# A change to a kernel

A Trainium2 kernel in raw Bass. Each change is traced through the code before it is run; then its result is given, and at the end why.

## The inputs

From the reference program:

~~~python
D_MODEL = 2048
BATCH = 1
SEQ = 256
DEPTH = 1
GRID_W = 64
N_META = 16
EPS = 1e-6
NEG_INF = -1e30
NA_HEADS = 8
NA_HEAD_DIM = 128
NA_WIN_ROWS = 8
NA_WIN_COLS = 16
NA_COL_BLOCK = 16
NA_KEY_COLS = NA_COL_BLOCK + NA_WIN_COLS
MLA_HEADS = 8
MLA_Q_RANK = 512
MLA_KV_RANK = 256
MLA_NOPE_DIM = 128
MLA_ROPE_DIM = 64
MLA_V_DIM = 128
MLA_QK_DIM = MLA_NOPE_DIM + MLA_ROPE_DIM
ROPE_THETA = 10000.0
Q_BLOCK = 128
D_FF = 5632
CONV_W = 3
NA_WIDTH = NA_HEADS * NA_HEAD_DIM
MLA_WIDTH = MLA_HEADS * MLA_V_DIM
D_MIX = NA_WIDTH + MLA_WIDTH
IN_COLS = 3 * NA_WIDTH + MLA_Q_RANK + MLA_KV_RANK + MLA_ROPE_DIM
IN_SPLITS = [NA_WIDTH, 2 * NA_WIDTH, 3 * NA_WIDTH, 3 * NA_WIDTH + MLA_Q_RANK, 3 * NA_WIDTH + MLA_Q_RANK + MLA_KV_RANK]
HEAD_DIM = 128
MOBA_HEADS = 8
MOBA_BLOCK = 256
MOBA_TOPK = 3
MOBA_Q_CHUNK = 32
SB_HEADS = 8
SB_Q_BLOCK = 128
POOL_WINDOWS = (2, 4, 8, 16)
POOL_GROUPS = len(POOL_WINDOWS)
POOL_GROUP = 256
POOL_WIDTH = POOL_GROUP * POOL_GROUPS
N_BRANCH = 3
def setup_inputs(seed=0):
    out = dict(first_inputs(seed))
    for name, value in second_inputs(seed + 1).items():
        if name != "x":
            out[name + "_2"] = value
    return out
def setup_inputs(seed=0):
    import zlib
    import numpy as np
    out = dict(_drawn_inputs(seed))
    spreads = {}
    factors = {'conv_b': 8.0,
     'norm_mix_2': 6.208,
     'norm_ffn_2': 17.829,
     'pool_scale_2': 8.0,
     'norm_final_2': 7.919,
     'rel_bias_2': 4.884}
    for name, (base, spread) in spreads.items():
        noise = np.random.default_rng([zlib.crc32(name.encode()), seed]).standard_normal(out[name].shape)
        drawn = base * np.exp(spread * noise) if base else spread * noise
        out[name] = __import__('jax').numpy.asarray(drawn.astype(out[name].dtype))
    for name, factor in factors.items():
        out[name] = (out[name] * factor).astype(out[name].dtype)
    return out
~~~

## The kernel

This version passes the check below. Parts that the changes do not touch are left out, as marked.

~~~python
from contextlib import ExitStack
import numpy as np
import concourse.bass as bass
from concourse import mybir
F32 = mybir.dt.float32
F32R = mybir.dt.float32r
ACT = mybir.ActivationFunctionType
ALU = mybir.AluOpType
AX_X = mybir.AxisListType.X
P = 128
D = 2048
DB = D // P
META = 16
SEQ = 256
L = META + SEQ
Q0 = META - 2
NQ = L - Q0
QT = 3
QR = NQ // QT
KR = -(-L // 3)
KR2 = L - 2 * KR
LN_EXP = "natural_log_exp_and_others"
HEADS = 8
# ... lines 24 to 27 left out
GRID = 64
ROWS = SEQ // GRID
RPR, RPW = 15, 2 * GRID - 1
ROPE = 64
CQB, CKVB = 4, 2
MLA_QK = 192
# ... lines 34 to 36 left out
GC = 512
# ... lines 38 to 40 left out
CD = DB // 2
CF = FFB // 2
CH = HEADS // 2
VEC_SIZES = dict(mix_g=DB, ffn_g=DB, conv_w=3 * FFB, conv_b=FFB, cq_g=CQB, ckv_g=CKVB, na_q_g=1,
                 na_k_g=1, q_nope_g=1, q_rope_g=1, k_nope_g=1, k_rope_g=1, out_g=DB, mix2_g=DB,
                 ffn2_g=DB, final_g=DB, pool_scale=HEADS)
VEC = {name: sum(list(VEC_SIZES.values())[:i]) for i, name in enumerate(VEC_SIZES)}
NVEC = sum(VEC_SIZES.values())
class At:
    def __init__(self, n=0, g=0):
        self.n, self.g = n, g
    def past(self, chunks, groups):
        return At(self.n + chunks, self.g + groups)
class Turn:
    def __init__(self, at, i, chunks, groups):
        assert chunks % RING == 0
        self.first, self.i, self.chunks, self.groups = at, i, chunks, groups
def chunks_behind(at, j=0):
    return at.n + j if isinstance(at, At) else at.i * at.chunks + (at.first.n + j)
def groups_behind(at, per, j=0):
    return at.g * per + j if isinstance(at, At) else at.i * (at.groups * per) + (at.first.g * per + j)
def shifted(at, chunks, groups):
    if isinstance(at, At):
        return at.past(chunks, groups)
    return Turn(at.first.past(chunks, groups), at.i, at.chunks, at.groups)
# ... lines 66 to 71 left out
def build(nc, hT, wts, vecs, ident, ones, tril, triu, rot, cos_sin, rp, meta_b, na_mask, relT, onehot,
# ... lines 73 to 75 left out
    with ExitStack() as ctx:
        def sb(name, shape, dt=F32):
            return ctx.enter_context(nc.sbuf_tensor(name, shape, dt))
        def sem(name):
            return ctx.enter_context(nc.semaphore(name))
        h = sb("h", [P, DB, L])
        xh = sb("xh", [P, DB, L], F32R)
        xl = sb("xl", [P, DB, L], F32R)
# ... lines 84 to 86 left out
        vec = sb("vec", [P, NVEC])
        ident_s = sb("ident_s", [P, P])
        ones_s = sb("ones_s", [P, P])
        rstd = sb("rstd", [P, L])
        rs_a = sb("rs_a", [P, L])
# ... lines 92 to 99 stand in the diff
        BIG = 90496
        arena = (nc.sbuf_usable_end - BIG) // 32 * 32
        assert nc.sbuf_base <= arena
        def at(name, offset, shape, dt=F32):
            return nc.alloc_sbuf_tensor_at(name, shape, dt, offset=arena + offset)
        qkv = at("qkv", 0, [P, 3 * HEADS, L])
        mixah = at("mixah", 0, [P, HEADS, L], F32R)
        mixal = at("mixal", 8704, [P, HEADS, L], F32R)
# ... lines 108 to 110 left out
        knope = at("knope", 47872, [P, HEADS, L])
        vmla = at("vmla", 56576, [P, HEADS, L])
        qnope = at("qnope", 65280, [P, HEADS, L])
        mixbh = at("mixbh", 65280, [P, HEADS, L], F32R)
        mixbl = at("mixbl", 47872, [P, HEADS, L], F32R)
        T0 = 73984
        sq2 = at("sq2", T0, [P, 2, L])
        qn = at("qn", T0 + 2176, [P, L])
        kn = at("kn", T0 + 3264, [P, L])
        qr = at("qr", T0 + 4352, [ROPE, L])
        kr = at("kr", T0 + 5440, [ROPE, L])
        vc = at("vc", T0 + 6528, [P, L])
        vt = at("vt", T0 + 7616, [P, 3, P])
        sx = at("sx", T0 + 9152, [P, 3, L])
        pt = at("pt", T0 + 12416, [P, 3, NQ])
# ... lines 126 to 132 stand in the diff
        relT_s = at("relT_s", T0 + 6144, [BUCKETS, HEADS])
        bias = at("bias", 26112, [P, 3, L])
        mask_s = at("mask_s", 29376, [P, 3, L])
# ... lines 136 to 161 left out
        acc = ctx.enter_context(nc.psum_tensor("acc", [P, 4, 512], F32))
        aux = ctx.enter_context(nc.psum_tensor("aux", [P, 4, 512], F32))
        cos_s, sin_s, kpe, kpe_sq = (tab[:, k, :] for k in range(4))
# ... lines 165 to 169 left out
        bank_free = sem("bank_free")
# ... lines 171 to 175 left out
        ss_ready, ss_sum, rs_ready = sem("ss_ready"), sem("ss_sum"), sem("rs_ready")
# ... lines 177 to 180 left out
        bias_landed, bias_masked, bias_free = sem("bias_landed"), sem("bias_masked"), sem("bias_free")
        dist_landed, dist_sum, dist_ready, dist_stored = (
            sem("dist_landed"), sem("dist_sum"), sem("dist_ready"), sem("dist_stored"))
        mask_landed, tables_landed = sem("mask_landed"), sem("tables_landed")
        pool_step, pool_ready = sem("pool_step"), sem("pool_ready")
# ... lines 186 to 203 stand in the diff
        AT_KVUP = AT_QUP.past(6, 4)
        AT_QKV = AT_KVUP.past(4, 4)
        AT_OUTB = AT_QKV.past(6 * CD, 6)
# ... lines 207 to 222 left out
        def flat(ap):
            return ap.rearrange("p e n -> p (e n)")
# ... lines 225 to 308 left out
        def _(act):
            def high_part(at, j):
                j += AHEAD
                act.wait_ge(raw_landed[slot_of(at, j)], loads_of_slot(at, j) * 16)
                if not (isinstance(at, At) and at.n + j < RING):
                    act.wait_ge(chunk_used, chunks_behind(at, j - RING + 1))
                act.activation(whi[:, slot_of(at, j), :], raw[:, slot_of(at, j), :], ACT.Copy).then_inc(hi_ready, 1)
# ... lines 316 to 318 left out
            def inv_rms(dst, src, n_features, wait, wait_n, done):
                act.wait_ge(wait, wait_n)
                act.activation(dst, src, ACT.Ln, scale=1.0 / n_features, bias=eps_s[:, 0:1])
                act.drain()
                act.activation(dst, dst, ACT.Exp, scale=-0.5).then_inc(done, 1)
            def residual(at, b0, gain, cols, dst_cols, chunks, first=0):
                high_parts(at, chunks, first)
                for ob in range(4):
                    act.wait_ge(bank_free, groups_behind(at, 4, 4 + ob + 1))
                    if gain is not None:
                        act.activation(xh[:, bass.ds(b0 + ob, 1), dst_cols], h[:, bass.ds(b0 + ob, 1), cols],
                                       ACT.Copy, scale=vec[:, bass.ds(b0 + (VEC[gain] + ob), 1)])\
                            .then_inc(xh_ready, 1)
                n = cols.stop - cols.start
# ... lines 333 to 363 stand in the diff
            high_parts(At(-AHEAD, 0), AHEAD)
            for q in range(4):
# ... lines 366 to 371 left out
                act.activation(quad_b[:, :, :], h[:, 4 * q:4 * q + 4, :], ACT.Square).then_inc(sq_ready, 1)
# ... lines 373 to 375 left out
            def latent(at, k0, blocks, gain):
                act.wait_ge(bank_free, groups_behind(at, 4, 4 + 4))
# ... lines 378 to 380 left out
            latent(AT_CQ, 0, CQB, VEC["cq_g"]).then_inc(lat_hi, 1)
# ... lines 382 to 387 left out
            act.activation(kpe_sq, kpe, ACT.Square).then_inc(lat_hi, 1)
            for g, c in enumerate((2, 2, 1, 1)):
                high_parts(AT_QUP.past(sum((2, 2, 1, 1)[:g]), g), c)
            inv_rms(rs_b[:], aux[:, 3, 0:L], CKVB * P, lat_sum, 2, lat_rs)
            for g in range(4):
# ... lines 393 to 436 stand in the diff
            with act.Fori(1, 4) as i:
                residual(Turn(AT_OUTA, i, CH, 1), i * 4, "ffn_g", slice(Q0, L), slice(Q0, L), CH)
# ... lines 439 to 442 left out
            def ffn(start, turn0, k, before_silu):
                def turn(at, i, first):
# ... lines 445 to 447 left out
                    act.activation(quad_b[:, :, 0:SEQ], quad_b[:, :, 0:SEQ], ACT.Silu).then_inc(silu_out, 1)
                    high_parts(shifted(at, CD, 1), CD, before_silu)
                    act.wait_ge(bank_free, groups_behind(at, 4, 4 + 8))
                    act.activation(acth[:, bass.ds(i * 4, 4), :], quad_a[:, :, 0:SEQ], ACT.Copy).then_inc(act_hi, 1)
# ... lines 452 to 543 left out
        def _(dve):
            def low_part(at, j):
                j += AHEAD
                dve.wait_ge(hi_ready, chunks_behind(at, j + 1))
                dve.tensor_tensor(wlo[:, slot_of(at, j), :], raw[:, slot_of(at, j), :],
                                  whi[:, slot_of(at, j), :].bitcast(F32), ALU.subtract).then_inc(lo_ready, 1)
# ... lines 550 to 557 left out
            def times_rms(at, chunks, dst, cols, scale=None, rows=P):
                scale = rstd if scale is None else scale
                n = cols.stop - cols.start
                for ob in range(4):
                    wait_block(at, chunks, ob)
                    dve.tensor_tensor(dst(ob), acc[0:rows, ob, 0:n], scale[0:rows, cols], ALU.mult)\
                        .then_inc(bank_free, 1)
# ... lines 565 to 570 left out
            def residual(at, b0, chunks, gain, cols, dst_cols, xh0, sq0, scale=None, first=0):
                low_parts(at, chunks, first)
                n = cols.stop - cols.start
                for ob in range(4):
                    wait_block(at, chunks, ob)
                    src = acc[:, ob, 0:n]
                    if scale is not None:
                        dve.tensor_tensor(quad_a[:, ob, 0:n], src, scale[:, 0:n], ALU.mult)
                        dve.drain()
                        src = quad_a[:, ob, 0:n]
                    hb = flat(h[:, bass.ds(b0 + ob, 1), cols])
                    dve.tensor_tensor(hb, src, hb, ALU.add).then_inc(bank_free, 1)
# ... lines 583 to 593 left out
                add_squares(n).then_inc(x_ready, 1)
            def scaled_scores(a, hd, bias=None, bias_ready=None):
# ... lines 596 to 628 stand in the diff
            dve.sem_inc(bank_free, 4)
            dve.sem_inc(eps_ready, 1)
            for a in (MLA, NA, MOBA):
                dve.sem_inc(a.s["done"], 1)
# ... lines 633 to 643 left out
            dve.wait_ge(rs_ready, 1)
# ... lines 645 to 677 left out
            dve.drain()
            dve.tensor_tensor(kpe, kpe, kpe_g, ALU.add)
            for g in range(4):
                at = AT_KVUP.past(g, g)
                low_parts(at, 1)
                if g == 0:
                    dve.wait_ge(lat_rs, 2)
# ... lines 685 to 754 stand in the diff
                         lambda b: i * 4 + (DB + b), i + 5, rs_a)
            dve.memset(quad_a[:, :, NQ:NQ + 1], 0.0)
            def ffn(start, turn0, k, conv):
                c0 = Q0 if conv else META
                nt = L - c0
                def turn(at, i):
                    low_parts(at, CD)
                    dve.wait_ge(rs_ready, k)
                    times_rms(at, CD, lambda ob: (quad_a if conv else quad_b)[:, ob, 0:nt], slice(c0, L))
                    dve.drain()
                    if conv:
                        for tap in range(3):
                            low_part(shifted(at, CD, 1), tap)
                            if tap:
                                dve.drain()
# ... lines 770 to 906 left out
        def _(pe):
            def chunk(at, j, chunks, x_hi, x_lo, n, blocks=4, width=P, row=GC, per_chunk=2):
                slot = slot_of(at, j)
                pe.wait_ge(lo_ready, chunks_behind(at, j + 1))
                for ob in range(blocks):
                    if j == 0:
                        pe.wait_ge(bank_free, groups_behind(at, 4, ob + 1))
                    w = ROPE if blocks < 4 and ob == blocks - 1 else width
                    dst = acc[0:w, ob, 0:n]
                    for t in range(per_chunk):
                        c = t * row + ob * width
                        hi, lo = whi[:, slot, c:c + w], wlo[:, slot, c:c + w]
                        kt = j * per_chunk + t
                        pe.matmul(dst, hi, x_hi(kt), start=kt == 0, stop=False)
                        pe.matmul(dst, hi, x_lo(kt), start=False, stop=False)
                        last = pe.matmul(dst, lo, x_hi(kt), start=False, stop=kt == chunks * per_chunk - 1)
                    if j == chunks - 1 and ob < blocks - 1:
                        last.then_inc(block_done, 1 if ob < blocks - 2 else 5 - blocks)
                last.then_inc(chunk_used, 1)
            def group(at, chunks, *args, waits={}, **kwargs):
                for j in range(chunks):
# ... lines 928 to 936 stand in the diff
                        pe.wait_ge(x_ready, x0 + j // 2 + 1)
                    chunk(at, j, CD, x_hi, x_lo, n)
                    if j == CD - 2:
                        token_sums(x_ready, x0 + 4)
            def transpose_probabilities(a, hd):
# ... lines 942 to 948 stand in the diff
                pe.wait_ge(a.s["ptc"], hd + 1)
# ... lines 950 to 956 stand in the diff
                for kt, k, nk in tiles:
                    last = pe.transpose(aux[0:nk, 3, kt * P:kt * P + P], src[:, k:k + nk], ident_s[:])
                return last
            def x1(t):
                return lambda kt: t[:, kt, :]
            def x2(t):
                return lambda kt: t[:, kt, 0:SEQ]
            def xq(t):
                return lambda kt: t[:, kt, 0:NQ]
# ... lines 966 to 972 left out
            for j in range(CD):
                chunk(AT_CKV, j, CD, x1(xh), x1(xl), L, blocks=3)
                if j == 3:
                    pe.wait_ge(lat_hi, 1)
                    pe.wait_ge(rs_ready, 1)
# ... lines 978 to 990 left out
            pe.matmul(aux[0:ROPE, 2, 0:L], rot_s[:], kpe_g, start=True, stop=True).then_inc(kpe_rot, 1)
            pe.wait_ge(lat_ready, 2)
            for g in range(4):
# ... lines 994 to 1050 stand in the diff
            def ffn(start, c0, c1, n, x0):
                def turn(at, first):
                    xs = (lambda kt: xh[:, kt, c0:c0 + n], lambda kt: xl[:, kt, c0:c0 + n], n)
# ... lines 1054 to 1144 left out
def _chunks(w, c0, c1, rows=2, width=GC):
    part = w[:, c0:c1]
    if c1 - c0 < width:
        part = np.concatenate([part, np.zeros((w.shape[0], width - (c1 - c0)), w.dtype)], axis=1)
    n = w.shape[0] // (rows * P)
    return part.reshape(n, rows, P, width).transpose(0, 2, 1, 3).reshape(n, P, rows * width)
def _layout(inputs):
# ... lines 1152 to 1155 left out
    def groups(w, lo=0, hi=None):
        for c in range(lo, w.shape[1] if hi is None else hi, GC):
            stream.append(_chunks(w, c, c + GC))
    w_in = one["w_in"]
    q_cols = 3 * HEADS * P
# ... lines 1161 to 1164 left out
    rope_cols = q_up[:, :, P:].reshape(-1, HEADS * ROPE)
    for c in range(0, HEADS * ROPE, 4 * ROPE):
        stream.append(_chunks(rope_cols, c, c + 4 * ROPE, rows=4, width=4 * ROPE))
# ... lines 1168 to 1174 stand in the diff
        groups(one["w_gate"], c, c + GC)
        groups(one["w_up"], c, c + GC)
# ... lines 1177 to 1206 left out
        na_q_g=column(f["na_q_g"][0]), na_k_g=column(f["na_k_g"][0]),
        q_nope_g=column(f["mla_q_g"][0, :P]), q_rope_g=column(f["mla_q_g"][0, P:], ROPE),
        k_nope_g=column(f["mla_k_g"][0, :P]), k_rope_g=column(f["mla_k_g"][0, P:], ROPE),
        out_g=np.concatenate([_blocks(f["na_out_g"], HEADS), _blocks(f["mla_out_g"], HEADS)], axis=1),
# ... lines 1211 to 1217 left out
    rows = np.zeros((HEADS, RPR, RPW), rpb.dtype)
# ... lines 1219 to 1225 left out
    half = ROPE // 2
    rot = np.zeros((ROPE, ROPE), f4)
# ... lines 1228 to 1268 left out
~~~

## The check

Each version is built for the chip and then run in the instruction-level simulator with its race detector on. The run must end, and the outputs must be finite and agree with the reference within bounds. A version can fail by a data race, a semaphore race, a deadlock, NaN or inf, wrong values, a read of memory that it has not written, or a refusal by the build. The simulator fills memory that was never written with NaN and refuses most reads of bytes that still belong to an earlier tile.

## Change 1, to the kernel above

~~~diff
--- before.py
+++ after.py
@@ -92,8 +92,8 @@
         rs_b = sb("rs_b", [P, L])
         ss = sb("ss", [P, L])
         small = sb("small", [P, 4, 3])
-        quad_a = sb("quad_a", [P, 4, L])
-        quad_b = sb("quad_b", [P, 4, L])
+        quads = sb("quads", [P, 2, 4, L])
+        quad_a, quad_b = quads[:, 0], quads[:, 1]
         eps_s = sb("eps_s", [P, 1])
         rot_s = sb("rot_s", [ROPE, ROPE])
         tab = sb("tab", [ROPE, 4, L])
@@ -126,7 +126,19 @@
         sqr = at("sqr", T0 + 12416, [ROPE, L])
         qg = at("qg", T0 + 13504, [ROPE, L])
         osq = at("osq", T0 + 14592, [P, NQ])
+        oq = at("oq", T0, [P, 4, NQ])
         mq = at("mq", T0, [P, 3, SEQ])
+        sq2_na = at("sq2_na", 32640, [P, 2, L])
+        qn_na = at("qn_na", 34816, [P, L])
+        kn_na = at("kn_na", 35904, [P, L])
+        vc_na = at("vc_na", 36992, [P, L])
+        osq_na = at("osq_na", 38080, [P, NQ])
+        spare = quads[:].rearrange("p a e n -> p (a e n)")
+        sx_na = spare[:, 0:3 * L].rearrange("p (t n) -> p t n", t=3)
+        pt_na = spare[:, 3 * L:3 * (L + NQ)].rearrange("p (t n) -> p t n", t=3)
+        vt_na = spare[:, 3 * (L + NQ):3 * (L + NQ + P)].rearrange("p (t n) -> p t n", t=3)
+        small_na = spare[:, 3 * (L + NQ + P):3 * (L + NQ + P) + 12].rearrange("p (k t) -> p k t", k=4)
+        ss_na = rs_a
         dist = quad_a[0:HEADS].rearrange("p e n -> p (e n)")[:, 0:DISTS + 1]
         onehot_s = at("onehot_s", T0 + 2048, [BUCKETS, DISTS + 1])
         neg_s = at("neg_s", T0 + 4096, [HEADS, DISTS + 1])
@@ -186,18 +198,19 @@
         yb_hi, gate_out = sem("yb_hi"), sem("gate_out")
         m_sum, m_hi, m_ready = sem("m_sum"), sem("m_hi"), sem("m_ready")
         out_ready, stored = sem("out_ready"), sem("stored")
-        STEPS = ("sq", "sums", "rs", "qk", "vtp", "vt", "scores", "sx", "exp", "p", "pt", "ptc", "ptd", "pv", "out", "done")
+        STEPS = ("sq", "vc", "sums", "rot", "rs", "qk", "vtp", "vt", "scores", "sx", "exp", "p", "pt", "ptc", "ptd", "pv", "out", "done")
         S = {k: {s: sem(f"{k}_{s}") for s in STEPS} for k in ("na", "mla", "moba")}
         SB = {s: sem(f"sb_{s}") for s in ("copy", "z", "v", "zs", "ln", "sp", "cum", "u", "exp", "a", "pv", "out", "done")}
         class Att:
-            def __init__(self, kind, rows, tiles, keys, key_rows, scale):
+            def __init__(self, kind, rows, tiles, keys, key_rows, scale, sx, pt, vt, osq, small, ss):
+                self.sx, self.pt, self.vt, self.osq, self.small, self.ss = sx, pt, vt, osq, small, ss
                 self.kind, self.rows, self.tiles, self.keys, self.scale = kind, rows, tiles, keys, scale
                 self.nq = rows * tiles
                 self.kt = [(k // key_rows, k, min(key_rows, keys - k)) for k in range(0, keys, key_rows)]
                 self.s = S[kind]
-        NA = Att("na", QR, QT, L, KR, float(P) ** -0.5)
-        MLA = Att("mla", QR, QT, L, KR, float(MLA_QK) ** -0.5)
-        MOBA = Att("moba", P, SEQ // P, SEQ, P, float(P) ** -0.5)
+        NA = Att("na", QR, QT, L, KR, float(P) ** -0.5, sx_na, pt_na, vt_na, osq_na, small_na, ss_na)
+        MLA = Att("mla", QR, QT, L, KR, float(MLA_QK) ** -0.5, sx, pt, vt, osq, small, ss)
+        MOBA = Att("moba", P, SEQ // P, SEQ, P, float(P) ** -0.5, sx, pt, vt, osq, small, ss)
         AT_CQ = At()
         AT_CKV = AT_CQ.past(CD, 1)
         AT_QUP = AT_CKV.past(CD, 1)
@@ -333,31 +346,39 @@
                 act.activation(quad_b[:, :, 0:n], h[:, bass.ds(b0, 4), cols], ACT.Square).then_inc(sq_ready, 1)
             def exponentials(a, hd):
                 act.wait_ge(a.s["sx"], hd + 1)
-                src, scale = (aux, a.scale) if a is MLA else (sx, 1.0)
+                src, scale = (aux, a.scale) if a is MLA else (a.sx, 1.0)
                 for t in range(a.tiles):
-                    last = act.activation(sx[0:a.rows, t, 0:a.keys], src[0:a.rows, t, 0:a.keys], ACT.Exp,
-                                          bias=small[0:a.rows, 0, t:t + 1], scale=scale,
-                                          accum_out=small[0:a.rows, 1, t:t + 1])
+                    last = act.activation(a.sx[0:a.rows, t, 0:a.keys], src[0:a.rows, t, 0:a.keys], ACT.Exp,
+                                          bias=a.small[0:a.rows, 0, t:t + 1], scale=scale,
+                                          accum_out=a.small[0:a.rows, 1, t:t + 1])
                 last.then_inc(a.s["exp"], 1)
             def copy_transposed(a, hd):
                 act.wait_ge(a.s["pt"], hd + 1)
                 r = a.kt[0][2]
-                act.activation(pt[0:r, 0:2, 0:a.nq], aux[0:r, 0:2, 0:a.nq], ACT.Copy).then_inc(a.s["ptc"], 1)
+                act.activation(a.pt[0:r, 0:2, 0:a.nq], aux[0:r, 0:2, 0:a.nq], ACT.Copy).then_inc(a.s["ptc"], 1)
             def copy_values_transposed(a):
-                act.activation(flat(vt[0:KR, 0:2, :]), aux[0:KR, 3, 0:2 * P], ACT.Copy)
-                act.activation(vt[0:KR2, 2, :], aux[0:KR2, 3, 2 * P:3 * P], ACT.Copy).then_inc(a.s["vt"], 1)
+                act.activation(flat(a.vt[0:KR, 0:2, :]), aux[0:KR, 3, 0:2 * P], ACT.Copy)
+                act.activation(a.vt[0:KR2, 2, :], aux[0:KR2, 3, 2 * P:3 * P], ACT.Copy).then_inc(a.s["vt"], 1)
             def outputs(a, hd, dst, gain):
                 act.wait_ge(a.s["pv"], hd + 1)
                 act.activation(flat(dst[:, bass.ds(hd, 1), 0:NQ]), aux[:, 3, 0:NQ], ACT.Copy,
                                scale=vec[:, bass.ds(hd + gain, 1)])
-                act.activation(osq[:], aux[:, 3, 0:NQ], ACT.Square).then_inc(a.s["out"], 1)
+                act.activation(a.osq[:], aux[:, 3, 0:NQ], ACT.Square).then_inc(a.s["out"], 1)
             def mla_squares(hd):
                 act.activation(sq2[:, 0, :], flat(qnope[:, bass.ds(hd, 1), :]), ACT.Square)
                 act.activation(sq2[:, 1, :], flat(knope[:, bass.ds(hd, 1), :]), ACT.Square)
+                act.activation(vc[:], flat(vmla[:, bass.ds(hd, 1), :]), ACT.Copy)
+            def mla_rope_squares(hd):
                 act.activation(sqr[:], flat(qrope[:, bass.ds(hd, 1), :]), ACT.Square)
                 act.activation(qg[:], flat(qrope[:, bass.ds(hd, 1), :]), ACT.Copy,
-                               scale=vec[0:ROPE, VEC["q_rope_g"]:VEC["q_rope_g"] + 1])
-                act.activation(vc[:], flat(vmla[:, bass.ds(hd, 1), :]), ACT.Copy).then_inc(MLA.s["sq"], 1)
+                               scale=vec[0:ROPE, VEC["q_rope_g"]:VEC["q_rope_g"] + 1]).then_inc(MLA.s["sq"], 1)
+            def na_squares(hd):
+                act.wait_ge(bank_free, 4 + 4 * (AT_QKV.g + 3 * (hd // 4) + 2))
+                act.activation(sq2_na[:], qkv[:, 0:2 * HEADS, :].rearrange("p (s e) n -> p s e n", e=HEADS)
+                               [:, :, hd, :], ACT.Square).then_inc(NA.s["sq"], 1)
+            def na_values(hd):
+                act.wait_ge(bank_free, 4 + 4 * (AT_QKV.g + 3 * (hd // 4) + 3))
+                act.activation(vc_na[:], qkv[:, 2 * HEADS + hd, :], ACT.Copy).then_inc(NA.s["vc"], 1)
             act.preload_act_table_set(LN_EXP)
             act.wait_ge(vec_landed, 16)
             act.wait_ge(eps_ready, 1)
@@ -393,44 +414,66 @@
                 high_parts(AT_KVUP.past(g, g), 1)
             act.wait_ge(dist_ready, 1)
             act.wait_ge(bank_free, 4 + 4 * AT_QKV.g)
-            with act.Fori(0, 2) as i:
-                at = Turn(AT_QKV, i, 3 * CD, 3)
-                for j in range(3 * CD):
-                    hd, step = i * 4 + j // 6, j % 6
-                    if step == 0:
-                        mla_squares(hd)
-                    high_part(at, j)
-                    if step == 0:
-                        inv_rms(sq2[:], aux[:, 0:2, 0:L], MLA_QK, MLA.s["sums"], hd + 1, MLA.s["rs"])
-                        copy_values_transposed(MLA)
-                    elif step == 3:
-                        exponentials(MLA, hd)
-                    elif step == 4:
-                        copy_transposed(MLA, hd)
-                    elif step == 5:
-                        outputs(MLA, hd, mixbh, VEC["out_g"] + HEADS)
-            def na_squares(hd):
-                act.activation(sq2[:], qkv[:, 0:2 * HEADS, :].rearrange("p (s e) n -> p s e n", e=HEADS)
-                               [:, :, bass.ds(hd, 1), :].rearrange("p s e n -> p s (e n)"), ACT.Square)
-                act.activation(vc[:], flat(qkv[:, bass.ds(hd + 2 * HEADS, 1), :]), ACT.Copy).then_inc(NA.s["sq"], 1)
-            def na_turn(at, i, last):
-                for k in range(2):
-                    hd = i * 2 + k
-                    inv_rms(sq2[:], aux[:, 0:2, 0:L], P, NA.s["sums"], hd + 1, NA.s["rs"])
-                    high_part(at, 2 * k)
-                    exponentials(NA, hd)
-                    act.wait_ge(NA.s["vtp"], hd + 1)
-                    copy_values_transposed(NA)
-                    high_part(at, 2 * k + 1)
-                    copy_transposed(NA, hd)
-                    if not (last and k == 1):
-                        na_squares(hd + 1)
-                    outputs(NA, hd, mixah, VEC["out_g"])
-            na_squares(0)
-            inv_rms(rs_b[:, 0:NQ], aux[:, 3, Q0:L], HEADS * P, ss_sum, 2, rs_ready)
-            with act.Fori(0, 3) as i:
-                na_turn(Turn(AT_OUTB, i, CH, 1), i, False)
-            na_turn(AT_OUTB.past(3 * CH, 3), 3, True)
+            mla_squares(0)
+            for j in range(6 * CD):
+                hd, step = j // 6, j % 6
+                na = hd - 4
+                if step == 0:
+                    if hd:
+                        outputs(MLA, hd - 1, mixbh, VEC["out_g"] + HEADS)
+                    mla_rope_squares(hd)
+                    if na >= 0:
+                        inv_rms(sq2_na[:], aux[:, 0:2, 0:L], P, NA.s["sums"], na + 1, NA.s["rs"])
+                    high_part(AT_QKV, j)
+                    if na >= 0:
+                        na_values(na)
+                elif step == 1:
+                    inv_rms(sq2[:], aux[:, 0:2, 0:L], MLA_QK, MLA.s["sums"], hd + 1, MLA.s["rs"])
+                    copy_values_transposed(MLA)
+                    high_part(AT_QKV, j)
+                elif step == 2:
+                    high_part(AT_QKV, j)
+                    if na >= 0:
+                        act.wait_ge(NA.s["vtp"], na + 1)
+                        copy_values_transposed(NA)
+                        exponentials(NA, na)
+                elif step == 3:
+                    high_part(AT_QKV, j)
+                    exponentials(MLA, hd)
+                elif step == 4:
+                    if na >= 0:
+                        copy_transposed(NA, na)
+                    high_part(AT_QKV, j)
+                    if na >= -1:
+                        na_squares(na + 1)
+                else:
+                    if na >= 0:
+                        outputs(NA, na, mixah, VEC["out_g"])
+                    copy_transposed(MLA, hd)
+                    high_part(AT_QKV, j)
+                    if hd + 1 < HEADS:
+                        mla_squares(hd + 1)
+            for hd in range(4, HEADS):
+                at = AT_OUTB.past((hd - 4) * CH, hd - 4)
+                if hd == 4:
+                    outputs(MLA, HEADS - 1, mixbh, VEC["out_g"] + HEADS)
+                else:
+                    outputs(NA, hd - 1, mixah, VEC["out_g"])
+                inv_rms(sq2_na[:], aux[:, 0:2, 0:L], P, NA.s["sums"], hd + 1, NA.s["rs"])
+                high_part(at, 0)
+                na_values(hd)
+                high_part(at, 1)
+                exponentials(NA, hd)
+                if hd == 4:
+                    inv_rms(rs_b[:, 0:NQ], aux[:, 3, Q0:L], HEADS * P, ss_sum, 2, rs_ready)
+                high_part(at, 2)
+                if hd + 1 < HEADS:
+                    na_squares(hd + 1)
+                act.wait_ge(NA.s["vtp"], hd + 1)
+                copy_values_transposed(NA)
+                copy_transposed(NA, hd)
+                high_part(at, 3)
+            outputs(NA, HEADS - 1, mixah, VEC["out_g"])
             high_parts(AT_OUTA, 2)
             inv_rms(rs_a[:, 0:NQ], aux[:, 3, Q0:L], HEADS * P, ss_sum, 3, rs_ready)
             residual(AT_OUTA, 0, "ffn_g", slice(Q0, L), slice(Q0, L), CH, 2)
@@ -596,33 +639,59 @@
                 R, T, K = a.rows, a.tiles, a.keys
                 dve.wait_ge(a.s["scores"], hd + 1)
                 if bias is None:
-                    dve.tensor_reduce(small[0:R, 3, 0:T], aux[0:R, 0:T, 0:K], AX_X, ALU.max, negate=True)
+                    dve.tensor_reduce(a.small[0:R, 3, 0:T], aux[0:R, 0:T, 0:K], AX_X, ALU.max, negate=True)
                     dve.drain()
-                    dve.tensor_scalar(small[0:R, 0, 0:T], small[0:R, 3, 0:T], a.scale, None, ALU.mult)\
+                    dve.tensor_scalar(a.small[0:R, 0, 0:T], a.small[0:R, 3, 0:T], a.scale, None, ALU.mult)\
                         .then_inc(a.s["sx"], 1)
                     return
                 dve.wait_ge(*bias_ready)
-                dve.scalar_tensor_tensor(sx[0:R, 0:T, 0:K], aux[0:R, 0:T, 0:K], a.scale, bias[0:R, 0:T, 0:K],
+                dve.scalar_tensor_tensor(a.sx[0:R, 0:T, 0:K], aux[0:R, 0:T, 0:K], a.scale, bias[0:R, 0:T, 0:K],
                                          ALU.mult, ALU.add).then_inc(bias_free, 1)
                 dve.drain()
-                dve.tensor_reduce(small[0:R, 0, 0:T], sx[0:R, 0:T, 0:K], AX_X, ALU.max, negate=True)\
+                dve.tensor_reduce(a.small[0:R, 0, 0:T], a.sx[0:R, 0:T, 0:K], AX_X, ALU.max, negate=True)\
                     .then_inc(a.s["sx"], 1)
             def probabilities(a, hd):
                 R, T, K = a.rows, a.tiles, a.keys
                 dve.wait_ge(a.s["exp"], hd + 1)
-                dve.reciprocal(small[0:R, 2, 0:T], small[0:R, 1, 0:T])
+                dve.reciprocal(a.small[0:R, 2, 0:T], a.small[0:R, 1, 0:T])
                 dve.drain()
                 for t in range(T):
-                    last = dve.tensor_scalar(sx[0:R, t, 0:K], sx[0:R, t, 0:K], small[0:R, 2, t:t + 1], None, ALU.mult)
+                    last = dve.tensor_scalar(a.sx[0:R, t, 0:K], a.sx[0:R, t, 0:K], a.small[0:R, 2, t:t + 1], None,
+                                             ALU.mult)
                 last.then_inc(a.s["p"], 1)
             def copy_transposed(a, hd):
                 dve.wait_ge(a.s["pt"], hd + 1)
-                dve.tensor_copy(pt[0:KR2, 2, 0:a.nq], aux[0:KR2, 2, 0:a.nq]).then_inc(a.s["ptd"], 1)
+                dve.tensor_copy(a.pt[0:KR2, 2, 0:a.nq], aux[0:KR2, 2, 0:a.nq]).then_inc(a.s["ptd"], 1)
             def outputs(a, hd, hi, lo, gain):
                 dve.wait_ge(a.s["out"], hd + 1)
                 dve.scalar_tensor_tensor(flat(lo[:, bass.ds(hd, 1), 0:NQ]), aux[:, 3, 0:NQ], vec[:, bass.ds(hd + gain, 1)],
                                          flat(hi[:, bass.ds(hd, 1), 0:NQ]).bitcast(F32), ALU.mult, ALU.subtract)
-                dve.tensor_tensor(ss[:, Q0:L], ss[:, Q0:L], osq[:], ALU.add).then_inc(a.s["done"], 1)
+                dve.tensor_tensor(a.ss[:, Q0:L], a.ss[:, Q0:L], a.osq[:], ALU.add).then_inc(a.s["done"], 1)
+            def mla_rotate(hd):
+                dve.wait_ge(MLA.s["sums"], hd + 1)
+                dve.tensor_tensor(sqr[:], aux[0:ROPE, 2, 0:L], sin_s, ALU.mult).then_inc(MLA.s["rot"], 1)
+                dve.tensor_tensor(qg[:], qg[:], cos_s, ALU.mult)
+            def mla_normed(hd):
+                dve.wait_ge(MLA.s["rs"], hd + 1)
+                dve.scalar_tensor_tensor(qn[:, 0:NQ], flat(qnope[:, bass.ds(hd, 1), Q0:L]),
+                                         vec[:, VEC["q_nope_g"]:VEC["q_nope_g"] + 1], sq2[:, 0, Q0:L],
+                                         ALU.mult, ALU.mult)
+                dve.drain()
+                dve.tensor_tensor(sqr[:], sqr[:], qg[:], ALU.add)
+                dve.scalar_tensor_tensor(kn[:], flat(knope[:, bass.ds(hd, 1), :]),
+                                         vec[:, VEC["k_nope_g"]:VEC["k_nope_g"] + 1], sq2[:, 1, :],
+                                         ALU.mult, ALU.mult)
+                dve.tensor_tensor(kr[:], kpe, sq2[0:ROPE, 1, :], ALU.mult)
+                dve.drain()
+                dve.tensor_tensor(qr[:, 0:NQ], sqr[:, Q0:L], sq2[0:ROPE, 0, Q0:L], ALU.mult)\
+                    .then_inc(MLA.s["qk"], 1)
+            def na_normed(hd):
+                dve.wait_ge(NA.s["rs"], hd + 1)
+                dve.scalar_tensor_tensor(qn_na[:, 0:NQ], qkv[:, hd, Q0:L],
+                                         vec[:, VEC["na_q_g"]:VEC["na_q_g"] + 1], sq2_na[:, 0, Q0:L], ALU.mult, ALU.mult)
+                dve.scalar_tensor_tensor(kn_na[:], qkv[:, HEADS + hd, :],
+                                         vec[:, VEC["na_k_g"]:VEC["na_k_g"] + 1], sq2_na[:, 1, :], ALU.mult, ALU.mult)\
+                    .then_inc(NA.s["qk"], 1)
             dve.memset(eps_s[:], EPS)
             dve.memset(ss[:], 0.0)
             dve.drain()
@@ -685,70 +754,78 @@
                 times_rms(at, 1, lambda ob: (knope if g < 2 else vmla)[:, 4 * (g % 2) + ob, :], slice(0, L), rs_b)
             dve.wait_ge(dist_sum, 1)
             dve.tensor_tensor(dist, aux[0:HEADS, 0, 0:DISTS + 1], neg_s[:], ALU.add).then_inc(dist_ready, 1)
-            with dve.Fori(0, 2) as i:
-                start = Turn(AT_QKV, i, 3 * CD, 3)
-                for j in range(3 * CD):
-                    hd, step = i * 4 + j // 6, j % 6
+            dve.memset(ss_na[:], 0.0)
+            dve.wait_ge(dist_stored, 16)
+            for j in range(6 * CD):
+                hd, step = j // 6, j % 6
+                na = hd - 4
+                def evict_group():
                     if j % CD == CD - 1:
-                        at = shifted(start, j - CD + 1, j // CD)
-                        times_rms(at, CD, lambda ob: flat(qkv[:, bass.ds(i * 12 + (j // CD * 4 + ob), 1), :]), slice(0, L))
-                    if step == 1:
-                        dve.wait_ge(MLA.s["rs"], hd + 1)
-                        dve.scalar_tensor_tensor(qn[:, 0:NQ], flat(qnope[:, bass.ds(hd, 1), Q0:L]),
-                                                 vec[:, VEC["q_nope_g"]:VEC["q_nope_g"] + 1], sq2[:, 0, Q0:L],
-                                                 ALU.mult, ALU.mult)
-                        dve.tensor_tensor(qg[:], qg[:], cos_s, ALU.mult)
-                        dve.tensor_tensor(sqr[:], aux[0:ROPE, 2, 0:L], sin_s, ALU.mult)
-                        dve.scalar_tensor_tensor(kn[:], flat(knope[:, bass.ds(hd, 1), :]),
-                                                 vec[:, VEC["k_nope_g"]:VEC["k_nope_g"] + 1], sq2[:, 1, :],
-                                                 ALU.mult, ALU.mult)
-                        dve.tensor_tensor(kr[:], kpe, sq2[0:ROPE, 1, :], ALU.mult)
-                        dve.drain()
-                        dve.tensor_tensor(sqr[:], sqr[:], qg[:], ALU.add)
-                        dve.drain()
-                        dve.tensor_tensor(qr[:, 0:NQ], sqr[:, Q0:L], sq2[0:ROPE, 0, Q0:L], ALU.mult)\
-                            .then_inc(MLA.s["qk"], 1)
-                    low_part(start, j)
-                    if step == 2:
-                        scaled_scores(MLA, hd)
-                    elif step == 3:
-                        probabilities(MLA, hd)
-                    elif step == 4:
-                        copy_transposed(MLA, hd)
-                    elif step == 5:
-                        outputs(MLA, hd, mixbh, mixbl, VEC["out_g"] + HEADS)
-            dve.drain()
-            dve.sem_inc(ss_ready, 1)
-            dve.wait_ge(rs_ready, 2)
-            dve.memset(ss[:], 0.0)
-            dve.wait_ge(dist_stored, 16)
-            with dve.Fori(0, 4) as i:
-                at = Turn(AT_OUTB, i, CH, 1)
-                for k in range(2):
-                    hd = i * 2 + k
-                    dve.wait_ge(NA.s["rs"], hd + 1)
-                    dve.scalar_tensor_tensor(qn[:, 0:NQ], flat(qkv[:, bass.ds(hd, 1), Q0:L]),
-                                             vec[:, VEC["na_q_g"]:VEC["na_q_g"] + 1], sq2[:, 0, Q0:L], ALU.mult, ALU.mult)
-                    dve.scalar_tensor_tensor(kn[:], flat(qkv[:, bass.ds(hd + HEADS, 1), :]),
-                                             vec[:, VEC["na_k_g"]:VEC["na_k_g"] + 1], sq2[:, 1, :], ALU.mult, ALU.mult)\
-                        .then_inc(NA.s["qk"], 1)
-                    low_part(at, 2 * k)
-                    scaled_scores(NA, hd, bias, (bias_masked, hd + 1))
-                    probabilities(NA, hd)
-                    low_part(at, 2 * k + 1)
-                    copy_transposed(NA, hd)
-                    outputs(NA, hd, mixah, mixal, VEC["out_g"])
+                        half, part = divmod(j // CD, 3)
+                        times_rms(AT_QKV.past(j - CD + 1, j // CD), CD,
+                                  lambda ob: qkv[:, part * HEADS + 4 * half + ob, :], slice(0, L))
+                if step == 0:
+                    if hd:
+                        outputs(MLA, hd - 1, mixbh, mixbl, VEC["out_g"] + HEADS)
+                    low_part(AT_QKV, j)
+                    if na >= 0:
+                        na_normed(na)
+                elif step == 1:
+                    mla_rotate(hd)
+                    low_part(AT_QKV, j)
+                    evict_group()
+                    mla_normed(hd)
+                elif step == 2:
+                    if na >= 0:
+                        scaled_scores(NA, na, bias, (bias_masked, na + 1))
+                    low_part(AT_QKV, j)
+                elif step == 3:
+                    if na >= 0:
+                        probabilities(NA, na)
+                    scaled_scores(MLA, hd)
+                    low_part(AT_QKV, j)
+                    evict_group()
+                elif step == 4:
+                    if na >= 0:
+                        copy_transposed(NA, na)
+                    probabilities(MLA, hd)
+                    low_part(AT_QKV, j)
+                else:
+                    copy_transposed(MLA, hd)
+                    if na >= 0:
+                        outputs(NA, na, mixah, mixal, VEC["out_g"])
+                    low_part(AT_QKV, j)
+                    evict_group()
+            for hd in range(4, HEADS):
+                at = AT_OUTB.past((hd - 4) * CH, hd - 4)
+                if hd == 4:
+                    outputs(MLA, HEADS - 1, mixbh, mixbl, VEC["out_g"] + HEADS)
+                    dve.drain()
+                    dve.sem_inc(ss_ready, 1)
+                else:
+                    outputs(NA, hd - 1, mixah, mixal, VEC["out_g"])
+                na_normed(hd)
+                low_part(at, 0)
+                scaled_scores(NA, hd, bias, (bias_masked, hd + 1))
+                low_part(at, 1)
+                probabilities(NA, hd)
+                low_part(at, 2)
+                copy_transposed(NA, hd)
+                low_part(at, 3)
+                if hd == 4:
+                    dve.wait_ge(rs_ready, 2)
+                    dve.memset(ss[:], 0.0)
                 for ob in range(4):
                     wait_block(at, CH, ob)
-                    dve.tensor_tensor(quad_a[:, ob, 0:NQ], acc[:, ob, 0:NQ], rs_b[:, 0:NQ], ALU.mult).then_inc(bank_free, 1)
+                    dve.tensor_tensor(oq[:, ob, :], acc[:, ob, 0:NQ], rs_b[:, 0:NQ], ALU.mult).then_inc(bank_free, 1)
                 dve.drain()
-                hq = h[:, bass.ds(i * 4, 4), Q0:L]
-                dve.tensor_tensor(hq, hq, quad_a[:, :, 0:NQ], ALU.add)
+                hq = h[:, 4 * (hd - 4):4 * (hd - 3), Q0:L]
+                dve.tensor_tensor(hq, hq, oq[:], ALU.add)
+            outputs(NA, HEADS - 1, mixah, mixal, VEC["out_g"])
             dve.drain()
             dve.sem_inc(ss_ready, 1)
             low_parts(AT_OUTA, 2)
             dve.wait_ge(rs_ready, 3)
-            dve.memset(ss[:], 0.0)
             residual(AT_OUTA, 0, CH, "ffn_g", slice(Q0, L), slice(Q0, L), lambda b: DB + b, 5, rs_a, 2)
             with dve.Fori(1, 4) as i:
                 residual(Turn(AT_OUTA, i, CH, 1), i * 4, CH, "ffn_g", slice(Q0, L), slice(Q0, L),
@@ -928,9 +1005,9 @@
                     if j in waits:
                         pe.wait_ge(*waits[j])
                     chunk(at, j, chunks, *args, **kwargs)
-            def token_sums(wait, n_wait):
+            def token_sums(wait, n_wait, of=ss):
                 pe.wait_ge(wait, n_wait)
-                pe.matmul(aux[:, 3, 0:L], ones_s[:], ss[:], start=True, stop=True).then_inc(ss_sum, 1)
+                pe.matmul(aux[:, 3, 0:L], ones_s[:], of[:], start=True, stop=True).then_inc(ss_sum, 1)
             def norm_in_first_group(at, x_hi, x_lo, n, x0):
                 for j in range(CD):
                     if j % 2 == 0:
@@ -942,7 +1019,7 @@
                 pe.wait_ge(a.s["p"], hd + 1)
                 for t in range(a.tiles):
                     for kt, k, nk in a.kt:
-                        last = pe.transpose(aux[0:nk, kt, t * a.rows:(t + 1) * a.rows], sx[0:a.rows, t, k:k + nk],
+                        last = pe.transpose(aux[0:nk, kt, t * a.rows:(t + 1) * a.rows], a.sx[0:a.rows, t, k:k + nk],
                                             ident_s[0:a.rows, 0:a.rows])
                 last.then_inc(a.s["pt"], 1)
             def weigh_values(a, hd):
@@ -950,7 +1027,7 @@
                 if len(a.kt) > 2:
                     pe.wait_ge(a.s["ptd"], hd + 1)
                 for kt, k, nk in a.kt:
-                    last = pe.matmul(aux[:, 3, 0:a.nq], vt[0:nk, kt, :], pt[0:nk, kt, 0:a.nq], start=kt == 0,
+                    last = pe.matmul(aux[:, 3, 0:a.nq], a.vt[0:nk, kt, :], a.pt[0:nk, kt, 0:a.nq], start=kt == 0,
                                      stop=kt == len(a.kt) - 1)
                 last.then_inc(a.s["pv"], 1)
             def transpose_values(src, tiles):
@@ -994,57 +1071,88 @@
                 group(AT_KVUP.past(g, g), 1, lambda kt: lath[:, CQB + kt, :], lambda kt: latl[:, CQB + kt, :], L)
             pe.wait_ge(dist_landed, 48)
             pe.matmul(aux[0:HEADS, 0, 0:DISTS + 1], relT_s[:], onehot_s[:], start=True, stop=True).then_inc(dist_sum, 1)
-            with pe.Fori(0, 2) as i:
-                start = Turn(AT_QKV, i, 3 * CD, 3)
-                for j in range(3 * CD):
-                    chunk(shifted(start, j // CD * CD, j // CD), j % CD, CD, x1(xh), x1(xl), L)
-                    hd, step = i * 4 + j // 6, j % 6
-                    if step == 0:
-                        pe.wait_ge(MLA.s["sq"], hd + 1)
-                        pe.wait_ge(MLA.s["done"], hd + 1)
-                        for k in range(2):
-                            pe.matmul(aux[:, k, 0:L], ones_s[:], sq2[:, k, :], start=True, stop=False)
-                        transpose_values(vc, MLA.kt)
-                        for k in range(2):
-                            pe.matmul(aux[:, k, 0:L], ones_s[0:ROPE, :], sqr[:] if k == 0 else kpe_sq, start=False, stop=True)
-                        pe.matmul(aux[0:ROPE, 2, 0:L], rot_s[:], qg[:], start=True, stop=True)\
-                            .then_inc(MLA.s["sums"], 1)
-                    elif step == 2:
-                        pe.wait_ge(MLA.s["qk"], hd + 1)
-                        for t in range(QT):
-                            pe.matmul(aux[0:QR, t, 0:L], qn[:, t * QR:(t + 1) * QR], kn[:], start=True, stop=False)
-                        for t in range(QT):
-                            last = pe.matmul(aux[0:QR, t, 0:L], qr[:, t * QR:(t + 1) * QR], kr[:], start=False, stop=True)
-                        last.then_inc(MLA.s["scores"], 1)
-                    elif step == 4:
-                        transpose_probabilities(MLA, hd)
-                    elif step == 5:
-                        weigh_values(MLA, hd)
-            token_sums(ss_ready, 1)
-            with pe.Fori(0, 4) as i:
-                at = Turn(AT_OUTB, i, CH, 1)
+            def mla_sums(hd):
+                pe.wait_ge(MLA.s["sq"], hd + 1)
+                pe.wait_ge(MLA.s["done"], hd + 1)
                 for k in range(2):
-                    hd = i * 2 + k
-                    pe.wait_ge(NA.s["sq"], hd + 1)
-                    for s in range(2):
-                        last = pe.matmul(aux[:, s, 0:L], ones_s[:], sq2[:, s, :], start=True, stop=True)
-                    last.then_inc(NA.s["sums"], 1)
-                    chunk(at, 2 * k, CH, xq(mixbh), xq(mixbl), NQ)
-                    pe.wait_ge(NA.s["qk"], hd + 1)
-                    for t in range(QT):
-                        last = pe.matmul(aux[0:QR, t, 0:L], qn[:, t * QR:(t + 1) * QR], kn[:], start=True, stop=True)
-                    last.then_inc(NA.s["scores"], 1)
-                    pe.wait_ge(NA.s["done"], hd + 1)
-                    if k == 0:
+                    pe.matmul(aux[:, k, 0:L], ones_s[:], sq2[:, k, :], start=True, stop=False)
+                transpose_values(vc, MLA.kt)
+                for k in range(2):
+                    pe.matmul(aux[:, k, 0:L], ones_s[0:ROPE, :], sqr[:] if k == 0 else kpe_sq, start=False, stop=True)
+                pe.matmul(aux[0:ROPE, 2, 0:L], rot_s[:], qg[:], start=True, stop=True).then_inc(MLA.s["sums"], 1)
+            def mla_scores(hd):
+                pe.wait_ge(MLA.s["qk"], hd + 1)
+                for t in range(QT):
+                    pe.matmul(aux[0:QR, t, 0:L], qn[:, t * QR:(t + 1) * QR], kn[:], start=True, stop=False)
+                for t in range(QT):
+                    last = pe.matmul(aux[0:QR, t, 0:L], qr[:, t * QR:(t + 1) * QR], kr[:], start=False, stop=True)
+                last.then_inc(MLA.s["scores"], 1)
+            def na_sums(hd):
+                pe.wait_ge(NA.s["sq"], hd + 1)
+                for s in range(2):
+                    last = pe.matmul(aux[:, s, 0:L], ones_s[:], sq2_na[:, s, :], start=True, stop=True)
+                last.then_inc(NA.s["sums"], 1)
+            def na_scores(hd):
+                pe.wait_ge(NA.s["qk"], hd + 1)
+                for t in range(QT):
+                    last = pe.matmul(aux[0:QR, t, 0:L], qn_na[:, t * QR:(t + 1) * QR], kn_na[:], start=True, stop=True)
+                last.then_inc(NA.s["scores"], 1)
+            def na_values(hd):
+                pe.wait_ge(NA.s["vc"], hd + 1)
+                pe.wait_ge(NA.s["done"], hd + 1)
+                transpose_values(vc_na, NA.kt).then_inc(NA.s["vtp"], 1)
+            for j in range(6 * CD):
+                chunk(AT_QKV.past(j // CD * CD, j // CD), j % CD, CD, x1(xh), x1(xl), L)
+                hd, step = j // 6, j % 6
+                na = hd - 4
+                if step == 0:
+                    if na >= 0:
+                        pe.wait_ge(NA.s["rs"], na + 1)
+                    mla_sums(hd)
+                elif step == 1 and na >= 0:
+                    pe.wait_ge(MLA.s["rs"], hd + 1)
+                    pe.wait_ge(MLA.s["rot"], hd + 1)
+                    na_scores(na)
+                    pe.wait_ge(MLA.s["vt"], hd + 1)
+                    na_values(na)
+                elif step == 2:
+                    if na >= 0:
+                        pe.wait_ge(NA.s["sx"], na + 1)
+                    mla_scores(hd)
+                elif step == 3 and na >= 0:
+                    pe.wait_ge(MLA.s["exp"], hd + 1)
+                    transpose_probabilities(NA, na)
+                elif step == 4:
+                    if na >= 0:
+                        weigh_values(NA, na)
+                    transpose_probabilities(MLA, hd)
+                elif step == 5:
+                    if na >= 0:
+                        pe.wait_ge(NA.s["done"], na + 2)
+                    weigh_values(MLA, hd)
+                    if na >= -1:
+                        na_sums(na + 1)
+            for hd in range(4, HEADS):
+                at = AT_OUTB.past((hd - 4) * CH, hd - 4)
+                for j in range(CH):
+                    chunk(at, j, CH, xq(mixbh), xq(mixbl), NQ)
+                    if j == 0:
+                        na_scores(hd)
+                        pe.wait_ge(MLA.s["done"], HEADS + 1)
+                    elif j == 1 and hd == 4:
+                        token_sums(ss_ready, 1)
+                    elif j == 2:
                         pe.wait_ge(rs_ready, 2)
-                    transpose_values(vc, NA.kt).then_inc(NA.s["vtp"], 1)
-                    chunk(at, 2 * k + 1, CH, xq(mixbh), xq(mixbl), NQ)
-                    transpose_probabilities(NA, hd)
-                    weigh_values(NA, hd)
+                        na_values(hd)
+                        transpose_probabilities(NA, hd)
+                    elif j == 3:
+                        weigh_values(NA, hd)
+                        if hd + 1 < HEADS:
+                            na_sums(hd + 1)
             for j in range(CH):
                 pe.wait_ge(NA.s["done"], 2 * j + 3)
                 if j == 2:
-                    token_sums(ss_ready, 2)
+                    token_sums(ss_ready, 2, ss_na)
                 chunk(AT_OUTA, j, CH, xq(mixah), xq(mixal), NQ)
             with pe.Fori(1, 4) as i:
                 group(Turn(AT_OUTA, i, CH, 1), CH, xq(mixah), xq(mixal), NQ)
@@ -1168,7 +1276,9 @@
     kv_up = one["w_kv_up"].reshape(-1, HEADS, 2, P)
     groups(kv_up[:, :, 0].reshape(-1, HEADS * P))
     groups(kv_up[:, :, 1].reshape(-1, HEADS * P))
-    groups(w_in, 0, q_cols)
+    for c in range(0, HEADS * P, GC):
+        for part in range(3):
+            groups(w_in, part * HEADS * P + c, part * HEADS * P + c + GC)
     groups(one["w_out"][HEADS * P:])
     groups(one["w_out"][:HEADS * P])
     for c in range(0, FF, GC):
~~~

### Trace

1. Hunks in order.
- Buffers: `quads` [P,2,4,L] replaces two tensors. New: `oq` at T0; `sq2_na`, `qn_na`, `kn_na`, `vc_na`, `osq_na` at 32640 and up; `sx_na`, `pt_na`, `vt_na`, `small_na` inside `quads`; `ss_na = rs_a`.
- Semaphores `vc` and `rot` per kind; `Att` carries its scratch.
- ACT helpers use `a.*`; MLA squares are split; `na_squares`/`na_values` wait on `bank_free`.
- ACT, DVE and PE main loops are unrolled: NA heads 0-3 beside MLA heads 4-7, NA heads 4-7 beside OUTB.
- DVE: `mla_rotate`, `mla_normed`, `na_normed`; the last `memset(ss)` goes; OUTB evicts to `oq`.
- PE: `token_sums` takes `of`.
- Layout: `w_in` streamed as q, k, v per half.

2. Sizes. L=272, NQ=258, QR=86, KR=91, KR2=90. `spare` has 2176 elements; views end at 816, 1590, 1974, 1986, so they fit. `quads` has the bytes of the two old tensors. In the arena, `mask_s` ends at 29376+3264=32640. The NA scratch runs 32640, 34816, 35904, 36992, 38080, and ends at 38080+1032=39112. Lines 108 to 110 are left out, so the neighbour before `knope` at 47872 is not printed; an 8704-byte `qrope` ending there would start at 39168, past 39112. No overlap is shown.

3. Do weight order and eviction agree? The stream gives q0,k0,v0,q1,k1,v1, each 512 columns. `divmod(j // CD, 3)` with destination `part * HEADS + 4 * half + ob` gives 0-3, 8-11, 16-19, 4-7, 12-15, 20-23. Group ends are j=7,15,23,31,39,47, with j%6 = 1,3,5,1,3,5, exactly the steps that call `evict_group`. All six are evicted.

4. Do NA reads of `qkv` follow eviction? `na_squares(0)` runs at j=22 with threshold 4+4*(g+2), met by j=15. `na_values(0)` at j=24 needs three groups, met at j=23. `na_squares(4)` at j=46 needs five, met at j=39; `na_values(4)` needs six, met at j=47. DVE reaches 47 with no need of that ACT step. `bank_free` has one visible incrementer, DVE.

5. Aliases `mixah` (0) and `mixal` (8704) cover the q and k slots. NA output `na` replaces slots na and 8+na only after `pv`, which follows `qk`, the last read of those slots. The half-1 evictions hit slots 4-7 and 12-15, while heads 0-3 occupy the others. Disjoint.

6. PSUM `aux`, middle trip hd=4, na=0. Step 0: PE waits `NA.s["rs"]` 1 (ACT read banks 0,1), then `MLA.s["done"]` 5 (bank 3 free), then writes 0-3. Step 1: `na_scores` writes 0-2 after `MLA.rs` (banks 0,1 read) and `MLA.rot` (bank 2 read); `na_values` writes 3 after `MLA.vt`. Step 2: `mla_scores` overwrites 0-2 after `NA.sx`, whose increment follows the drained PSUM read. Could ACT still need bank 3? It does, for the NA values, but nothing writes bank 3 yet.

7. Step 3: NA transposes overwrite 0-2 after `MLA.exp` 5, the last MLA score read. Step 4: `weigh_values(NA)` waits `ptc` and `ptd`; ACT copied `vt_na` before issuing `ptc`, so bank 3 is read. MLA transposes then reuse 0-2. Step 5: `NA.done` na+2=2 is the seed 1 plus one output; only then does MLA pv write bank 3. `na_sums(1)` writes 0,1 after MLA's `ptc`, waited in `weigh_values`. The Trainium skill's PSUM page says two engines on one bank and quadrant collide even for reads; concurrent readers here are ACT on 0,1 or 3 and DVE on 2, ACT on 3 and DVE on 0-2, or ACT on 0,1 and DVE on 3.

8. First trips, hd=0-2: no NA work; `mla_scores` waits `qk`, which follows both `rs` and the DVE bank 2 read. hd=3 adds `na_squares(0)` and `na_sums(0)`, consumed by `NA.rs` at hd=4.

9. MLA scratch overlaps: `pt` 12416-15512, `sqr` 12416, `qg` 13504, `osq` 14592-15624. Does the later MLA output let `sqr` land on a live `pt`? ACT runs `outputs(MLA, hd-1)`, waiting `pv`, before `mla_rope_squares(hd)`. `osq` starts where `qg` ends. DVE's next `pt` tile 2 write comes after its own read of `osq`. `mla_squares(hd+1)` rewrites `sq2`, `vc` after `MLA.pt`, past their readers.

10. DVE hazards. The skill's Vector page says same-engine read-after-write is not safe by itself. `mla_rotate` writes `sqr` and `qg`; `mla_normed` drains before adding them, and again before `qr`. `kn` and `kr` precede that second drain, so `qk` covers them. `oq` is drained before the add to h.

11. `dist` shares bytes with `sx_na`; DVE waits `dist_stored` 16 before the loop. ACT waits `dist_ready` before `sq2` covers `onehot_s`. `ss_na` is fully zeroed, summed, read by `token_sums(ss_ready, 2, ss_na)`, then overwritten by ACT after `ss_sum` 3. The removed clear of `ss`: its last MLA add precedes `memset(ss)` at hd==4 after `rs_ready` 2, and NA adds go to `ss_na`; `ss` is still zero.

12. OUTB, hd=4. Chunk 0 reads `mixbh`/`mixbl` heads 0,1, finished by `done` 8 at the last `mla_sums`. `MLA.done` 9 gates chunks 1-3. Bank 3: token sum after that wait, `na_values` after `rs_ready` 2. For hd=5-7, `NA.done` hd+1 frees bank 3. `oq` ends at T0+4128 over dead MLA `sq2`, `qn`, `kn`. Last trip, hd=7: no next squares or sums, and `outputs(NA, 7)` stands after the loop on both engines. OUTA waits `done` 3,5,7,9; the seed plus eight makes 9.

13. Cycles? ACT at hd=4 waits `ss_sum` 2; PE issues it after chunk 1, needing only `ss_ready` 1, raised earlier on DVE. Chunk 2 needs `low_part(2-AHEAD)`, and `high_part(2)` at most chunk 2 used even if AHEAD equals RING; PE places that chunk before its wait on `rs_ready`. In the main loop ACT's step 3 `high_part` precedes `exponentials`, DVE's scores precede `low_part`, and PE's chunk precedes its wait for `MLA.exp`. No cycle.

14. Bias is now needed at j=26 instead of in OUTB. `bias_free` still advances once per NA head. The loader and masker lie in lines 225 to 308, left out, so their queue order cannot be checked. Six added semaphores are few against the 256 on the core, of which some are reserved, though the total is not printed.

15. Nothing traced fails. The riskiest access is `na_scores` onto banks 0-2 while MLA sums are being consumed, closed by the waits on `MLA.s["rs"]` and `MLA.s["rot"]`. The remaining doubt is the unseen bias queue and layout lines. The forecast is a pass.

Verdict before the run: it passes the check (chance of passing: 82 in 100).

### Result

The version passed the check. It also gave the right result on a Trainium2 chip.

## Why change 1 passed

A near version failed with a data race:

~~~text
RaceCondition: Single-core race (core 0)
READ(sqr_69) without proper synchronization with prior op WRITE(sqr_69) which is DVE instruction #115, but this READ is only synchronized with DVE instructions through #112.
Prior Instruction I-3227 : DVE TensorTensor wait:S[mla_sums]>=1 out=[dt.float32@sqr_69_set:[[272, 64], [1, 272]]] in=[dt.float32@aux_set+1024:[[2048, 64], [1, 272]], dt.float32@tab_set+272:[[1088, 64], [1, 272]]] op=AluOpType.mult  update:S[mla_rot]++1
Current Instruction I-3233 : DVE TensorTensor out=[dt.float32@sqr_69_set:[[272, 64], [1, 272]]] in=[dt.float32@sqr_69_set:[[272, 64], [1, 272]], dt.float32@qg_70_set:[[272, 64], [1, 272]]] op=AluOpType.add 
~~~

From that version to this one:

~~~diff
--- before.py
+++ after.py
@@ -677,4 +677,5 @@
                                          vec[:, VEC["q_nope_g"]:VEC["q_nope_g"] + 1], sq2[:, 0, Q0:L],
                                          ALU.mult, ALU.mult)
+                dve.drain()
                 dve.tensor_tensor(sqr[:], sqr[:], qg[:], ALU.add)
                 dve.scalar_tensor_tensor(kn[:], flat(knope[:, bass.ds(hd, 1), :]),
~~~

The easiest place to break is `sqr`, now written in `mla_rotate` and read in `mla_normed`, both on the Vector engine. Between that write and the add stand the `qg` product, `low_part`, `evict_group` and, inside `mla_normed`, the `qn` product. None waits for the rotation: `MLA.s["rs"]` comes from an ACT step that waits only for `MLA.s["sums"]`, and `MLA.s["rot"]` is waited for by PE alone. The line that closes it is `dve.drain()` before `dve.tensor_tensor(sqr[:], sqr[:], qg[:], ALU.add)`.

The near version lacks exactly that line. Its message names the pair: I-3227, the multiply that updates `mla_rot`, writes `sqr_69`; I-3233, the add, reads it while synchronized only through DVE #112, with the write at #115. The wait `mla_sums>=1` places it at head 0. In the kernel before the change both products and the add stood in one block with a drain between them; splitting the block made that drain a separate obligation.

The deciding rule is the checker's, from the message: program order on the Vector engine does not order a read after a write. The Trainium skill's Vector page agrees that such a read needs synchronization, but measured that one intervening DVE op removes the stale read. Here several intervene, so harm on a chip without the drain is unproven (not run). The version with the drain gave the right result on a chip.

The trace in hindsight. The forecast was right. Step 10 decided it: it cites the same-engine rule and closes `sqr` and `qg` with the drain before the add, the line the near version lacks. Step 15 ranked `na_scores` on banks 0-2 as riskiest; the near run shows only the `sqr` pair failing. Recounted: scratch end 39112, view end 1986, group ends 7 to 47, `oq` 4128 bytes, six semaphores. Step 2 guessed `qrope` at 39168 from left-out lines, and step 14 left the bias loader open; the pass shows no conflict in either for this run.

To carry over. When a block on one engine is split into two helpers with other work between, check that each buffer written in the first and read in the second still has a drain or a wait that covers that write; a wait on another engine's semaphore counts only if that semaphore's increment itself follows, directly or through other engines, from a wait that covers the write.
